# Transformer forward pass with four attention kinds, 256 tokens, width 1024

A Trainium2 kernel in raw Bass, and a series of changes to it. Each change is traced through the code, then its result is given.

The kernel carries 256 tokens of width 1024 through a gated linear attention block, a stick-breaking attention block, their two MLPs, and two layers that join forgetting attention and retention with a convolution-gated feed-forward part. Weights arrive in chunks through six `raw` slots. For each chunk the scalar engine makes a rounded part in `whi` and the vector engine the remainder in `wlo`, three slots each, and the tensor engine multiplies with both and then raises `chunk_used`. PSUM is split into `acc`, four banks, and `ring`, four banks that GEMMs, scores and norms share in turn. All ordering between engines comes from hand-counted semaphores: a producer increments on its last instruction and a consumer waits for a running total.

## The inputs

The reference program's inputs, by name, type and shape:

~~~text
x: float32 [1, 256, 1024]
gla_w_in: float32 [1, 1024, 3088]
gla_w_a2: float32 [1, 16, 512]
gla_b_a: float32 [1, 512]
gla_norm_g: float32 [1, 256]
gla_w_o: float32 [1, 1024, 1024]
kv_w: float32 [1024, 2048]
sb_w_q: float32 [1, 1024, 1024]
sb_w_o: float32 [1, 1024, 1024]
mlp_w_up: float32 [2, 1024, 4096]
mlp_w_down: float32 [2, 4096, 1024]
ln_g: float32 [2, 2, 1024]
ln_b: float32 [2, 2, 1024]
p_2: float32 [2, 1, 256, 256]
attn_norm_w_2: float32 [2, 1024]
w_in_2: float32 [2, 1024, 3592]
forget_bias_2: float32 [2, 8]
w_out_2: float32 [2, 1024, 1024]
ffn_norm_w_2: float32 [2, 1024]
w_up_2: float32 [2, 1024, 5632]
conv_w_2: float32 [2, 3, 2816]
conv_b_2: float32 [2, 2816]
w_down_2: float32 [2, 2816, 1024]
ple_norm_w_2: float32 [2, 1024]
w_ple_gate_2: float32 [2, 1024, 1024]
w_ple_proj_2: float32 [2, 256, 1024]
final_norm_w_2: float32 [1024]
~~~

## The kernel

This version passes the check below. Parts that the changes do not touch are left out, as marked.

~~~python
import concourse.bass as bass
from concourse import mybir
from contextlib import ExitStack
import numpy as np
S = 256
D = 1024
NT = D // 128
FF = 4096
FF2 = 2816
DEPTH = 2
CW = 2048
N_UP = FF // 256
N_FF = FF2 // 256
FT = FF2 // 128
ALPHA = (2.0 * DEPTH) ** 0.25
LN_EPS, RMS_EPS = 1e-5, 1e-6
GN_EPS = LN_EPS
GLA_H, SB_H, FOX_H, RET_H = 4, 16, 8, 8
GLA_SCALE = 128 ** -0.5
C_GLA_IN = 0
C_GLA_O = C_GLA_IN + 12
C_MLP = [C_GLA_O + 4, 0]
C_SB_IN = C_MLP[0] + 2 * N_UP
C_SB_O = C_SB_IN + 12
# ... lines 25 to 27 left out
C_IN = [C_B2 + PER_B2 * n for n in range(DEPTH)]
C_OUT = [c + 14 for c in C_IN]
C_FFN = [c + 18 for c in C_IN]
C_PROJ = [c + 3 * N_FF for c in C_FFN]
C_GATE = [c + 1 for c in C_PROJ]
N_CHUNKS = C_B2 + PER_B2 * DEPTH
RAW, SPLIT = 6, 3
AHEAD = 2
FREE = dict(gla_in=0, mlp0=12, sb_in=12 + N_UP, mlp1=24 + N_UP, in0=24 + 2 * N_UP, in1=38 + 2 * N_UP)
ZERO = dict(mlp0=0, mlp1=1, ffn0=2, ffn1=3)
H_OF = {1: 0, 2: 4, 3: 8, 5: 12, 7: 16, 11: 18}
PV = dict(ln_g=0, ln_b=32, b_a=64, gla_g=68, attn_w=70, ffn_w=86, ple_w=102, fin_w=118, conv_w=126,
          conv_b=126 + 6 * FT)
NPV = 126 + 8 * FT
CONST = dict(ident=0, ones=128, blk=384, tri=512, neg=640, perm=768, scan=896, mask=1152, cos=1536, sin=1792, eps=2048)
NCONST = 2050
def build_program(nc, xT, wstream, wa1, wa2, wf, fbias, pT, params, consts, decay, out):
    f32, f32r = mybir.dt.float32, mybir.dt.float32r
    ALU, ACT = mybir.AluOpType, mybir.ActivationFunctionType
    ctx = ExitStack()
    with ctx:
        def sb(name, shape, dt=f32):
            return ctx.enter_context(nc.sbuf_tensor(name, shape, dt))
        def sem(name):
            return ctx.enter_context(nc.semaphore(name))
# ... lines 53 to 91 left out
        def wide(ap, n):
            return ap.unsqueeze(1).to_broadcast([ap.shape[0], n, ap.shape[1]])
        def pair(t, j):
            return t[:, 2 * j:2 * j + 2, :]
        def two(ap):
            return ap.rearrange("p (t s) -> p t s", t=2)
        acc = ctx.enter_context(nc.psum_tensor("acc", [128, NT, S], f32))
        ring = ctx.enter_context(nc.psum_tensor("ring", [128, 4, 512], f32))
        def bank(i):
            return ring[:, i, :]
        def acc_bank(i):
            return acc[:, 2 * i:2 * i + 2, :].rearrange("p t s -> p (t s)")
        def in_bank(j):
            return j if j < 4 else j % 2
# ... lines 106 to 141 left out
            def sync(self, ins):
                self.need(self.mark(ins))
        block = ctx.enter_context(nc.Block())
        @block.sync
        def _(sp):
# ... lines 147 to 159 left out
            sp.wait_ge(out_in, 4 * 16)
        def split_hi(act, c, m=0):
            if c >= N_CHUNKS:
                return
            act.wait_ge(raw_in[c % RAW], m * 16 + 16 * (c // RAW + 1))
            if c >= SPLIT:
                act.wait_ge(chunk_used, m * RAW + (c - SPLIT + 1))
            act.copy(whi[:, c % SPLIT, :], raw[:, c % RAW, :]).then_inc(hi_made, 1)
        def split_lo(dve, c, m=0):
            if c >= N_CHUNKS:
                return
            dve.wait_ge(hi_made, m * RAW + (c + 1))
            if c >= SPLIT:
                dve.wait_ge(chunk_used, m * RAW + (c - SPLIT + 1))
            dve.tensor_tensor(wlo[:, c % SPLIT, :], raw[:, c % RAW, :], whi[:, c % SPLIT, :].bitcast(f32),
                              ALU.subtract).then_inc(lo_made, 1)
        @block.tensor
        def _(pe):
# ... lines 178 to 181 left out
            def gemm(c, b, x_need=None, tokens_out=False, m=0):
                pe.wait_ge(lo_made, m * RAW + (c + 1))
                wh, wl = whi[:, c % SPLIT, :], wlo[:, c % SPLIT, :]
                outs = [bank(b)[:, t * 256:t * 256 + 256] for t in range(2)]
                if x_need is not None:
                    for k in range(NT):
                        if k % 2 == 0:
                            pe.wait_ge(x_made, 4 * x_need + k // 2 + 1)
                        for t in range(2):
                            w = slice(k * 256 + t * 128, k * 256 + t * 128 + 128)
                            mm = three(outs[t], wh[:, w], wl[:, w], xhi[:, k, :], xlo[:, k, :], k == 0 and t == 0,
                                       k == NT - 1, skip_group_check=True)
                    mm.then_inc(chunk_used, 1)
                    return
                for t in range(2):
                    for k in range(NT):
                        if tokens_out:
                            tok, w = slice(t * 128, t * 128 + 128), slice(k * 256, k * 256 + 256)
                            mm = three(outs[t], xhi[:, k, tok], xlo[:, k, tok], wh[:, w], wl[:, w], k == 0, k == NT - 1)
                        else:
                            w = slice(k * 256 + t * 128, k * 256 + t * 128 + 128)
                            mm = three(outs[t], wh[:, w], wl[:, w], xhi[:, k, :], xlo[:, k, :], k == 0, k == NT - 1)
                mm.then_inc(chunk_used, 1)
            def down(c, s, m=0, last=False):
                pe.wait_ge(lo_made, m * RAW + (c + 1))
                for k in range(2):
                    for t in range(NT):
# ... lines 209 to 211 left out
                        if last and k == 1 and t % 2 and t < NT - 1:
                            mm.then_inc(acc_done, 1)
                mm.then_inc(chunk_used, 1)
            def sums(src, made, base, o, done):
                for t in range(NT):
# ... lines 217 to 220 left out
            def layer_norm(n):
                sums(y, y_made, 4 * n, bank(0)[:, 0:S], mean_done)
                sums(sq, sq_made, 4 * n, bank(1)[:, 0:S], var_done)
            def squares_sum(n, o):
                pe.wait_ge(sq_summed, n + 1)
                pe.matmul(o, ones, sq[:, 0, :], start=True, stop=True).then_inc(var_done, 1)
            def ple_projection(c, L):
                pe.wait_ge(lo_made, c + 1)
                pe.wait_ge(p_lo, L + 1)
                for j in range(4):
                    pe.wait_ge(y_made, 4 * (6 + 3 * L) + j + 1)
                    for k in range(2):
                        for t in (2 * j, 2 * j + 1):
                            w = slice(k * D + t * 128, k * D + t * 128 + 128)
                            mm = three(acc[:, t, :], whi[:, c % SPLIT, w], wlo[:, c % SPLIT, w], hhi[:, 2, k, :],
                                       hlo[:, 2, k, :], k == 0 and t % 2 == 0, k == 1, skip_group_check=True)
                mm.then_inc(chunk_used, 1)
            def product(c, x_need):
                for j in range(4):
                    gemm(c + j, j, x_need if j == 0 else None)
            def product_by_rows(c0, X, before_high, after_first):
                for j in range(4):
# ... lines 243 to 245 left out
                    for half in range(2):
                        if j == 0 and half and before_high is not None:
                            pe.wait_ge(*before_high)
                        for k in range(2):
                            for t in range(4 * half, 4 * half + 4):
# ... lines 251 to 254 left out
                                if j == 3 and k == 1 and t % 2 and t < NT - 1:
                                    mm.then_inc(out_done, 1)
                    mm.then_inc(chunk_used, 1)
                    if j == 0 and after_first is not None:
                        after_first()
# ... lines 260 to 280 left out
            def ffn(L, x_need):
                c0, b = C_FFN[L], N_FF * L
                gemm(c0, 0, x_need)
                squares_sum(3 * L + 1, bank(3)[:, 0:S])
                gemm(c0 + 1, 1)
                pe.wait_ge(acc_zero, ZERO[f"ffn{L}"] + 1)
                pe.wait_ge(rs_made, 4 + 3 * L + 2)
                with pe.Fori(0, (N_FF - 1) // 2) as m:
                    for i in range(1, 3):
                        ca = c0 + 3 * i - 1
                        pe.wait_ge(a_copied, m * 2 + (b + i))
                        gemm(ca, 2 * (i % 2), m=m)
                        pe.wait_ge(prod_made, m * 2 + (b + i))
                        gemm(ca + 1, 2 * (i % 2) + 1, m=m)
                        pe.wait_ge(prod_lo, m * 2 + (b + i))
                        down(ca + 2, (i - 1) % 2, m=m)
                pe.wait_ge(prod_lo, b + N_FF)
                down(c0 + 3 * N_FF - 1, (N_FF - 1) % 2, last=True)
# ... lines 299 to 323 left out
            for h in range(GLA_H):
                pe.wait_ge(g_kend, h + 1)
                for t in range(2):
                    mm = pe.transpose(ring[:, t, h * 128:h * 128 + 128], kT[:, 4 + h, t * 128:t * 128 + 128], ident)
            mm.then_inc(g_ktd, 1)
            pe.wait_ge(g_dec, 1)
            for t in range(2):
                tok = slice(t * 128, t * 128 + 128)
                for h in range(GLA_H):
                    mm = pe.matmul(ring[:, 2 + t, h * 128:h * 128 + 128], kT[:, h, tok], qT[:, h, tok],
                                   start=True, stop=True)
                mm.then_inc(g_attd, 1)
            pe.wait_ge(g_ktc, 1)
            keT = two(yf[:, 0:1024])
            for n in range(3):
                r = slice(64 * (n % 2), 64 * (n % 2) + 64)
                if n == 1:
                    pe.wait_ge(g_attc, 2)
                if n == 2:
                    pe.wait_ge(g_st, 1)
                for h in range(GLA_H):
                    mm = pe.matmul(bank(2 * (n % 2) + h // 2)[:, (h % 2) * 256:(h % 2) * 256 + 256],
                                   keT[r, n // 2, h * 128:h * 128 + 128], v[r, n // 2, h * 256:h * 256 + 256],
                                   start=True, stop=True)
                mm.then_inc(g_ud, 1)
            pe.wait_ge(g_attm, 2)
            pe.wait_ge(g_st, 3)
            attm = two(sqf[:, 1024:2048])
            def variance(h):
                pe.wait_ge(g_sq, h + 1)
                if h >= 2:
                    pe.wait_ge(g_rs, h - 1)
                for e in range(2):
                    mm = pe.matmul(bank(2 + h % 2)[:, 0:256], ones, kT[:, 2 * h + e, :],
                                   start=(e == 0), stop=(e == 1))
                mm.then_inc(g_var, 1)
            for h in range(GLA_H):
                for e in range(2):
                    ec = h * 256 + e * 128
                    for t in range(2):
                        pe.matmul(acc[:, 2 * h + e, t * 128:t * 128 + 128], v[:, t, ec:ec + 128],
                                  attm[:, t, h * 128:h * 128 + 128], start=True, stop=False, skip_group_check=True)
                        for n in (2 * t, 2 * t + 1):
                            if n:
                                sc = (n - 1) * 1024 + ec
                                mm = pe.matmul(acc[:, 2 * h + e, n * 64:n * 64 + 64], misc[:, sc:sc + 128],
# ... lines 370 to 374 left out
            variance(GLA_H - 1)
            product_by_rows(C_GLA_O, 1, (g_rs, GLA_H), None)
            layer_norm(0)
            mlp(0, 2)
            layer_norm(1)
            wide_product(C_SB_IN, 12, FREE["sb_in"], 3, range(4, 8), {})
            for i in range(SB_H + 4):
                if i < SB_H:
                    h = i
                    if h >= 4:
                        pe.wait_ge(s_w, h - 3)
                    scores(bank(h % 4), kT[head(h), h // 2, :], qT[head(h), h // 2, :]).then_inc(s_z, 1)
                if 0 <= i - 2 < SB_H:
                    h = i - 2
# ... lines 389 to 392 left out
                    pe.matmul(b[:, 256:384], tri, L[:, 256:384], start=False, stop=True,
                              skip_group_check=True).then_inc(s_lw, 1)
                if 0 <= i - 4:
                    h = i - 4
                    pe.wait_ge(s_wm, h + 1)
                    values(h // 2, h, h * 64, sqf[:, (h % 3) * 384:(h % 3) * 384 + 384]).then_inc(s_o, 1)
            product(C_SB_O, 4)
            layer_norm(2)
            mlp(1, 5)
            layer_norm(3)
            for L in range(DEPTH):
                X = 6 + 4 * L
                def forget_logits():
                    if L == 0:
                        pe.wait_ge(wf_made, 1)
                    for k in range(NT):
                        mm = pe.matmul(acc[0:FOX_H, 0, :], wf_sb[:, L, k, :], hT[:, k, :], start=(k == 0),
                                       stop=(k == NT - 1))
                    mm.then_inc(f_log, 1)
                def scale_column():
                    pe.wait_ge(rs_made, 4 + 3 * L + 1)
                    for t in range(2):
                        mm = pe.matmul(acc[:, 4, t:t + 1], rs1[:, t * 128:t * 128 + 128], ident[:, 0:1],
                                       start=(t == 0), stop=True, skip_group_check=True)
                    mm.then_inc(r_col_done, 1)
                def rotate(n):
                    pe.wait_ge(gemm_free, FREE[f"in{L}"] + 8 + 2 * n)
                    if n == 0:
                        pe.wait_ge(r_col_copied, L + 1)
                    else:
                        pe.wait_ge(r_rdy, 2 * L + 1)
                    for t in range(4, NT):
# ... lines 425 to 427 left out
                def fox_step(i):
                    done = FOX_H * L
                    if i < FOX_H:
                        h, b = i, bank(2)
                        if h == 0:
                            pe.wait_ge(f_cum, L + 1)
                            pe.wait_ge(gemm_free, FREE[f"in{L}"] + 4)
                        else:
                            pe.wait_ge(f_mx, done + h)
                        q, k, nc_h = qT[head(h), h // 2, :], kT[head(h), h // 2, :], y[0:FOX_H, h, :]
                        pe.matmul(b[:, 0:128], q[:, 0:128], k[:, 0:128], start=True, stop=False, skip_group_check=True)
                        pe.matmul(b[:, 128:384], q[:, 128:256], k, start=False, stop=False, skip_group_check=True)
                        pe.matmul(b[:, 0:128], ones[0:FOX_H, :], nc_h[:, 0:128], start=False, stop=False,
                                  skip_group_check=True)
                        pe.matmul(b[:, 128:384], ones[0:FOX_H, :], nc_h, start=False, stop=True,
                                  skip_group_check=True).then_inc(f_z, 1)
                    if 0 <= i - 1 < FOX_H:
                        h = i - 1
                        b, P = bank(3), sqf[:, (h % 3) * 384:(h % 3) * 384 + 384]
                        pe.wait_ge(f_p, done + h + 1)
                        if h >= 1:
                            pe.wait_ge(f_tc, done + h)
                        pe.transpose(b[:, 0:128], P[:, 0:128], ident)
                        pe.transpose(b[:, 128:256], P[:, 128:256], ident)
                        pe.transpose(b[:, 256:384], P[:, 256:384], ident).then_inc(f_td, 1)
                    if 0 <= i - 2:
                        h = i - 2
                        if h == 0:
                            pe.wait_ge(gemm_free, FREE[f"in{L}"] + 6)
                        pe.wait_ge(f_tc, done + h + 1)
                        values(h // 2, h, h * 64,
                               sqf[:, 1152 + (h % 2) * 384:1536 + (h % 2) * 384]).then_inc(f_o, 1)
                for j in range(14):
                    if j >= 4:
                        pe.wait_ge(gemm_free, FREE[f"in{L}"] + (j - 3 if j < 6 else j - 1))
                    gemm(C_IN[L] + j, in_bank(j), X if j == 0 else None, j in (4, 5, 10, 11))
                    if j == 0:
                        forget_logits()
                    if j == 1:
                        squares_sum(3 * L, acc[:, 7, :])
                    if j == 3:
                        scale_column()
                    if j >= 4:
                        fox_step(j - 4)
                    if j in (8, 10):
                        rotate((j - 8) // 2)
                for i in range(RET_H + 2):
                    if i < RET_H:
                        h, t = i, 4 + i // 2
                        if h == 0:
                            pe.wait_ge(f_mx, FOX_H * (L + 1))
                            pe.wait_ge(r_rdy, 2 * L + 2)
                        if h == 1:
# ... lines 481 to 483 left out
                        if h >= 4:
                            pe.wait_ge(r_m, RET_H * L + h - 3)
                        scores(bank((2 + h) % 4), kT[head(h), t, :], qT[head(h), t, :]).then_inc(r_s, 1)
                    if i >= 2:
                        h = i - 2
# ... lines 489 to 511 left out
        def _(act):
# ... lines 513 to 523 left out
            def squares(n, src, made, base):
                for j in range(4):
                    act.wait_ge(made, base + j + 1)
                    act.activation(pair(sq, j), pair(src, j), ACT.Square).then_inc(sq_made, 1)
            def power(r, psum, scale, eps):
                own.sync(act.activation(r, psum, ACT.Ln, bias=eps_col[eps], scale=scale))
                return act.activation(r, r, ACT.Exp, scale=-0.5)
            def inverse_root(n, psum, eps):
                act.wait_ge(var_done, n + 1)
                power(rs1, psum, 1 / D, eps).then_inc(rs_made, 1)
            def ln_part(n):
                squares(n, y, yc_made, 4 * n)
# ... lines 536 to 541 left out
            def squares_of_h(n):
                squares(4 + n, hT, y_made, 4 * (4 + n))
            def evacuate(c, n, dest, between):
                for j in range(n):
                    split_hi(act, c + j + AHEAD)
                    act.wait_ge(chunk_used, c + j + 1)
                    d, func, scale = dest(j)
                    if func is None:
# ... lines 550 to 559 left out
            def mlp(n):
                c0, free, h0 = C_MLP[n], FREE[f"mlp{n}"], N_UP * n
                def hidden(c, i, m=0):
                    s = i % 3
                    act.wait_ge(chunk_used, m * RAW + (c + 1))
                    act.activation(pair(qT, s), two(bank(s)), ACT.Relu).then_inc(gemm_free, 1)
                    act.wait_ge(gemm_free, m * 3 + (free + i + 1))
# ... lines 567 to 576 left out
            def ffn(L):
                c0, b = C_FFN[L], N_FF * L
                def gelu(i, m=0):
                    s = i % 2
                    act.wait_ge(conv_made, m * 2 + (b + i + 1))
                    act.activation(kf[:, 1024 + s * 512:1536 + s * 512], kf[:, s * 512:s * 512 + 512],
                                   ACT.Gelu).then_inc(gelu_made, 1)
                def high(i, m=0):
                    s = i % 2
                    act.wait_ge(prod_made, m * 2 + (b + i + 1))
                    act.copy(hhi[:, s, :, :], two(gf[:, s * 512:s * 512 + 512])).then_inc(prod_hi, 1)
                split_hi(act, c0 + AHEAD)
                inverse_root(4 + 3 * L + 1, bank(3)[:, 0:S], RMS_EPS)
                split_hi(act, c0 + 1 + AHEAD)
                gelu(0)
                high(0)
                with act.Fori(0, (N_FF - 1) // 2) as m:
                    for i in range(1, 3):
                        ca = c0 + 3 * i - 1
                        split_hi(act, ca + AHEAD, m)
                        split_hi(act, ca + 1 + AHEAD, m)
                        gelu(i, m)
                        split_hi(act, ca + 2 + AHEAD, m)
                        high(i, m)
                split_hi(act, c0 + 3 * N_FF - 1 + AHEAD)
# ... lines 602 to 624 left out
            def gla_dest(j):
                if j < 4:
                    return pair(qT if j < 2 else kT, j % 2), None, None
                if j < 8:
                    return v_part(j - 4), None, None
# ... lines 630 to 632 left out
            act.wait_ge(g_ktd, 1)
            own.mark(act.copy(yf[:, 0:512], ring[:, 0, :]))
            act.copy(yf[:, 512:1024], ring[:, 1, :]).then_inc(g_ktc, 1)
            for t in range(2):
                act.wait_ge(g_attd, t + 1)
                act.copy(sqf[:, 1024 + t * 512:1536 + t * 512], ring[:, 2 + t, :]).then_inc(g_attc, 1)
            split_hi(act, C_GLA_O + AHEAD)
            def squares_of_o(h):
                act.wait_ge(g_od, h + 1)
                act.activation(pair(kT, h), pair(acc, h), ACT.Square).then_inc(g_sq, 1)
            def inverse_root_of_o(h):
                act.wait_ge(g_var, h + 1)
                power(rs[:, h * 256:h * 256 + 256], bank(2 + h % 2)[:, 0:256], 1 / 256, RMS_EPS).then_inc(g_rs, 1)
            def high_of_o(h):
                act.wait_ge(h_made, H_OF[1] + h + 1)
                act.copy(pair(xhi, h), pair(y, h)).then_inc(xh_made, 1)
            for i in range(GLA_H + 3):
                if i < GLA_H:
                    squares_of_o(i)
                if 0 <= i - 1 < GLA_H:
                    inverse_root_of_o(i - 1)
                if 0 <= i - 3:
                    high_of_o(i - 3)
            for j in range(1, 4):
                split_hi(act, C_GLA_O + j + AHEAD)
            ln_part(0)
            x_high(2, lambda j: pair(hT, j), from_h(2))
# ... lines 660 to 692 left out
            ln_part(3)
            for L in range(DEPTH):
                X = 6 + 4 * L
                if L:
                    act.wait_ge(p_lo, L)
                act.dma_start(two(gf[:, 1024:1536]), pT[L]).then_inc(p_in, 16)
                if L == 0:
                    for j in range(4):
                        weighted_high(0, "attn_w", 0, j)
                squares_of_h(3 * L)
                split_hi(act, C_IN[L] + AHEAD)
                inverse_root(4 + 3 * L, acc[:, 7, :], RMS_EPS)
                def forget_ln():
                    act.wait_ge(f_logit, L + 1)
                    own.sync(act.activation(cum[:, 0, :], cum[:, 1, :], ACT.Abs, bias=fb_sb[:, L:L + 1]))
                    own.sync(act.activation(cum[:, 0, :], cum[:, 0, :], ACT.Exp, scale=-1.0))
                    act.activation(cum[:, 0, :], cum[:, 0, :], ACT.Ln, bias=1.0).then_inc(f_ln, 1)
                def p_high():
                    act.wait_ge(p_in, 16 * (L + 1))
                    act.copy(hhi[:, 2, :, :], two(gf[:, 1024:1536])).then_inc(p_hi, 1)
                forget_ln()
                for j in (1, 2):
                    split_hi(act, C_IN[L] + j + AHEAD)
                act.wait_ge(r_col_done, L + 1)
                act.copy(r_col[:, :], acc[:, 4, 0:2]).then_inc(r_col_copied, 1)
                for j in (3, 4):
                    split_hi(act, C_IN[L] + j + AHEAD)
                def v_evacuate(j, part):
                    act.wait_ge(chunk_used, C_IN[L] + j + 1)
                    act.wait_ge(gemm_free, FREE[f"in{L}"] + j)
                    act.wait_ge(r_col_copied, L + 1)
                    dest, b = v_part(part), bank(in_bank(j))
                    own.mark(act.activation(dest[:, 0, :], b[:, 0:256], ACT.Copy, scale=r_col[:, 0:1]))
                    act.activation(dest[:, 1, :], b[:, 256:512], ACT.Copy, scale=r_col[:, 1:2]).then_inc(gemm_free, 1)
                for j in range(4, 14):
                    i = j - 4
                    if j in (4, 5, 10, 11):
                        v_evacuate(j, j - 4 if j < 6 else j - 8)
                    split_hi(act, C_IN[L] + j + 1 + AHEAD)
                    if 1 <= i <= FOX_H:
                        h = i - 1
# ... lines 734 to 737 left out
                    if i < FOX_H:
                        h = i
                        P = sqf[:, (h % 3) * 384:(h % 3) * 384 + 384]
# ... lines 741 to 750 left out
                load_exp_ln()
                act.wait_ge(chunk_used, C_IN[L] + 14)
                for j in range(2):
                    act.wait_ge(f_o, FOX_H * L + 4 * j + 4)
# ... lines 755 to 761 left out
                for j in range(2):
                    act.wait_ge(r_var, 2 * L + j + 1)
                    power(rs[:, j * 512:j * 512 + 512], acc_bank(2 + j), 1 / 64, GN_EPS).then_inc(r_rs, 1)
                split_hi(act, C_OUT[L] + 1 + AHEAD)
                for j in range(2):
                    act.wait_ge(h_made, H_OF[X + 1] + j + 1)
                    act.copy(pair(xhi, 2 + j), pair(y, 2 + j)).then_inc(xh_made, 1)
                for j in (2, 3):
                    split_hi(act, C_OUT[L] + j + AHEAD)
                act.wait_ge(chunk_used, C_OUT[L] + 4)
                for j in range(4):
                    weighted_high(3 * L + 1, "ffn_w", 8 * L, j)
# ... lines 774 to 782 left out
                for j in range(4):
                    if 1 <= j < 3:
                        split_hi(act, C_GATE[L] + j + AHEAD)
                    if j == 3 and L + 1 < DEPTH:
                        act.wait_ge(chunk_used, C_GATE[L] + 4)
                        for i in range(2):
                            weighted_high(3 * L + 3, "attn_w", 8 * L + 8, i)
# ... lines 790 to 800 left out
        def _(dve):
# ... lines 802 to 809 left out
            def zero_acc(s, n):
                dve.wait_ge(s, n)
                dve.memset(acc[:, :, :], 0.0).then_inc(acc_zero, 1)
            def residual(j, psum):
                dve.scalar_tensor_tensor(pair(y, j), pair(hT, j), ALPHA, psum, ALU.mult, ALU.add).then_inc(y_made, 1)
            def layer_norm(n, X):
                dve.wait_ge(y_made, 4 * n + 4)
                dve.wait_ge(mean_done, n + 1)
                for j in range(4):
                    dve.scalar_tensor_tensor(pair(y, j), wide(bank(0)[:, 0:S], 2), -1 / D, pair(y, j), ALU.mult,
                                             ALU.add).then_inc(yc_made, 1)
                dve.wait_ge(yc_made, 4 * n + 4)
                dve.wait_ge(rs_made, n + 1)
                for j in range(4):
                    own.sync(dve.tensor_tensor(pair(y, j), pair(y, j), wide(rs1, 2), ALU.mult))
                    for t in (2 * j, 2 * j + 1):
                        ins = dve.tensor_scalar(hT[:, t, :], y[:, t, :], par("ln_g", 8 * n + t), par("ln_b", 8 * n + t),
                                                ALU.mult, ALU.add)
                    ins.then_inc(y_made if X is None else h_made, 1)
                    for i in ([j - 1] if j else []) + ([3] if j == 3 else []):
                        if X is None:
                            weighted_low(6, "attn_w", 0, [i])
                        else:
                            x_low(X, lambda i: pair(hT, i), [i])
            def weighted_low(X, w, i0, js=range(4)):
                for j in js:
                    dve.wait_ge(xh_made, 4 * X + j + 1)
                    for t in (2 * j, 2 * j + 1):
                        ins = dve.scalar_tensor_tensor(xlo[:, t, :], hT[:, t, :], par(w, i0 + t),
                                                       xhi[:, t, :].bitcast(f32), ALU.mult, ALU.subtract)
                    ins.then_inc(x_made, 1)
            def sum_squares(n):
                dve.wait_ge(sq_made, 4 * (4 + n) + 4)
                own.sync(dve.tensor_tensor(sq[:, 0:4, :], sq[:, 0:4, :], sq[:, 4:8, :], ALU.add))
                own.sync(dve.tensor_tensor(sq[:, 0:2, :], sq[:, 0:2, :], sq[:, 2:4, :], ALU.add))
                dve.tensor_tensor(sq[:, 0, :], sq[:, 0, :], sq[:, 1, :], ALU.add).then_inc(sq_summed, 1)
# ... lines 846 to 851 left out
            def mlp(n):
                c0, free, h0 = C_MLP[n], FREE[f"mlp{n}"], N_UP * n
                def hidden(i, m=0):
                    s = i % 3
                    dve.wait_ge(gemm_free, m * 3 + (free + i + 1))
                    dve.tensor_tensor(pair(kT, s), pair(qT, s), pair(qT, s), ALU.mult).then_inc(hid_sq, 1)
                    dve.wait_ge(hid_sq, m * 3 + (h0 + i + 1))
                    dve.wait_ge(hid_hi, m * 3 + (h0 + i + 1))
# ... lines 860 to 869 left out
                split_lo(dve, c0 + 2 * N_UP - 1 + AHEAD)
            def rows_ready(inst, c, j):
                if j < 3:
                    dve.wait_ge(out_done, 3 * inst + j + 1)
                else:
                    dve.wait_ge(chunk_used, c + 4)
            def acc_ready(inst, c, j):
                if j < 3:
                    dve.wait_ge(acc_done, 3 * inst + j + 1)
                else:
                    dve.wait_ge(chunk_used, c + 1)
            def ffn(L):
                c0, b = C_FFN[L], N_FF * L
                pads = qf[:, 0:1032].rearrange("p (a s) -> p a s", a=4)[:, :, 0:2]
                own.sync(dve.memset(pads, 0.0))
                def a_part(c, i, m=0):
                    s = i % 2
                    dve.wait_ge(chunk_used, m * RAW + (c + 1))
                    pad = qf[:, s * 516:s * 516 + 516].rearrange("p (t s) -> p t s", t=2)
                    dve.tensor_tensor(pad[:, :, 2:258], two(bank(2 * s)), wide(rs1, 2), ALU.mult).then_inc(a_copied, 1)
                def conv(i, m=0):
                    s = i % 2
                    dve.wait_ge(a_copied, m * 2 + (b + i + 1))
                    for step in range(3):
                        for t in range(2):
                            o = kf[:, s * 512 + t * 256:s * 512 + t * 256 + 256]
                            at = s * 516 + t * 258 + 2 - step
                            tile = m * 4 + (2 * i + t)
                            w = pv[:, bass.ds(tile + (PV["conv_w"] + (3 * L + 2 - step) * FT), 1)]
                            if step == 0:
                                bias = pv[:, bass.ds(tile + (PV["conv_b"] + L * FT), 1)]
                                ins = dve.tensor_scalar(o, qf[:, at:at + 256], w, bias, ALU.mult, ALU.add)
                            else:
                                ins = dve.scalar_tensor_tensor(o, qf[:, at:at + 256], w, o, ALU.mult, ALU.add)
                        ins.then_inc(conv_step if step < 2 else conv_made, 1)
                        if step < 2:
                            dve.wait_ge(conv_step, m * 4 + (2 * (b + i) + step + 1))
                def gated(c, i, m=0):
                    s = i % 2
                    dve.wait_ge(gelu_made, m * 2 + (b + i + 1))
                    a = two(kf[:, 1024 + s * 512:1536 + s * 512])
                    dve.tensor_tensor(a, a, wide(rs1, 2), ALU.mult).then_inc(gelu_scaled, 1)
                    dve.wait_ge(gelu_scaled, m * 2 + (b + i + 1))
                    dve.wait_ge(chunk_used, m * RAW + (c + 1))
                    dve.tensor_tensor(gf[:, s * 512:s * 512 + 512], kf[:, 1024 + s * 512:1536 + s * 512],
                                      bank(2 * s + 1), ALU.mult).then_inc(prod_made, 1)
                def low(i, m=0):
                    s = i % 2
                    dve.wait_ge(prod_made, m * 2 + (b + i + 1))
                    dve.wait_ge(prod_hi, m * 2 + (b + i + 1))
                    dve.tensor_tensor(hlo[:, s, :, :], two(gf[:, s * 512:s * 512 + 512]), hhi[:, s, :, :].bitcast(f32),
                                      ALU.subtract).then_inc(prod_lo, 1)
                split_lo(dve, c0 + AHEAD)
                dve.wait_ge(rs_made, 4 + 3 * L + 2)
                a_part(c0, 0)
                conv(0)
                split_lo(dve, c0 + 1 + AHEAD)
                gated(c0 + 1, 0)
                low(0)
                with dve.Fori(0, (N_FF - 1) // 2) as m:
                    for i in range(1, 3):
                        ca = c0 + 3 * i - 1
                        split_lo(dve, ca + AHEAD, m)
                        a_part(ca, i, m)
                        conv(i, m)
                        split_lo(dve, ca + 1 + AHEAD, m)
                        gated(ca + 1, i, m)
                        split_lo(dve, ca + 2 + AHEAD, m)
                        low(i, m)
                split_lo(dve, c0 + 3 * N_FF - 1 + AHEAD)
# ... lines 940 to 968 left out
            for h in range(GLA_H):
                dve.tensor_tensor(kT[:, 4 + h, :], kT[:, h, :], y[:, h, :], ALU.mult).then_inc(g_kend, 1)
            split_lo(dve, 6 + AHEAD)
            dve.wait_ge(g_exp, 3)
            dve.wait_ge(g_kend, GLA_H)
            own.mark(dve.scalar_tensor_tensor(qf[:, 0:1024], qf[:, 0:1024], GLA_SCALE, sqf[:, 0:1024], ALU.mult, ALU.mult))
            dve.tensor_tensor(kf[:, 0:1024], kf[:, 0:1024], sqf[:, 1024:2048], ALU.mult).then_inc(g_dec, 1)
            for c in range(7, 12):
                split_lo(dve, c + AHEAD)
            for n in range(3):
                dve.wait_ge(g_ud, n + 1)
                for h in range(GLA_H):
                    u = bank(2 * (n % 2) + h // 2)[:, (h % 2) * 256:(h % 2) * 256 + 256]
                    at = n * 1024 + h * 256
                    if n == 0:
                        ins = dve.tensor_copy(misc[:, at:at + 256], u)
                    else:
                        d = sqf[:, h * 256 + n * 64 + 63:h * 256 + n * 64 + 64]
                        ins = dve.scalar_tensor_tensor(misc[:, at:at + 256], misc[:, at - 1024:at - 768], d, u,
                                                       ALU.mult, ALU.add)
                ins.then_inc(g_st, 1)
                dve.wait_ge(g_st, n + 1)
            split_lo(dve, C_GLA_O + AHEAD)
            for h in range(GLA_H):
                dve.wait_ge(g_rs, h + 1)
                own.sync(dve.tensor_tensor(pair(y, h), pair(acc, h), wide(rs[:, h * 256:h * 256 + 256], 2), ALU.mult))
                for e in range(2):
                    t = 2 * h + e
# ... lines 997 to 1003 left out
            def after_product(c, n):
                for j in range(4):
                    split_lo(dve, c + j + AHEAD)
                    dve.wait_ge(chunk_used, c + j + 1)
                    residual(j, two(bank(j)))
            def after_mlp(n):
# ... lines 1010 to 1034 left out
            mlp(1)
            after_mlp(1)
            layer_norm(3, None)
            def add_to_h(j, psum):
                dve.tensor_tensor(pair(hT, j), pair(hT, j), psum, ALU.add).then_inc(y_made, 1)
            for L in range(DEPTH):
                X = 6 + 4 * L
                if L:
                    weighted_low(X, "attn_w", 8 * L, (2, 3))
                    split_lo(dve, C_IN[L] - 1 + AHEAD)
                sum_squares(3 * L)
                split_lo(dve, C_IN[L] + AHEAD)
                dve.wait_ge(rs_made, 4 + 3 * L + 1)
                dve.wait_ge(f_log, L + 1)
                dve.tensor_tensor(cum[:, 1, :], acc[0:FOX_H, 0, :], rs1[0:FOX_H, :], ALU.mult).then_inc(f_logit, 1)
                def scaled(j, dest, scale=1.0):
                    dve.wait_ge(chunk_used, C_IN[L] + j + 1)
                    if j in (6, 12):
                        dve.wait_ge(gemm_free, FREE[f"in{L}"] + j)
                    dve.scalar_tensor_tensor(dest, two(bank(in_bank(j))), scale, wide(rs1, 2), ALU.mult,
                                             ALU.mult).then_inc(gemm_free, 1)
                scaled(0, pair(qT, 0), 0.125)
                split_lo(dve, C_IN[L] + 1 + AHEAD)
                dve.wait_ge(f_ln, L + 1)
                own.sync(dve.tensor_scalar(cum[:, 1, :], cum[:, 1, :], fb_sb[:, L:L + 1], 0.0, ALU.add, ALU.min))
                own.sync(dve.tensor_tensor(cum[:, 1, :], cum[:, 1, :], cum[:, 0, :], ALU.subtract))
                own.sync(dve.tensor_tensor_scan(cum[:, 2, :], cst[0:FOX_H, CONST["ones"]:CONST["ones"] + S], cum[:, 1, :],
                                                0.0, ALU.mult, ALU.add))
                dve.scalar_tensor_tensor(y[0:FOX_H, :, :], wide(cum[:, 2, :], FOX_H), -1.0,
                                         ident[0:FOX_H, 0:FOX_H].unsqueeze(2).to_broadcast([FOX_H, FOX_H, S]),
                                         ALU.mult, ALU.mult).then_inc(f_cum, 1)
                scaled(1, pair(qT, 1), 0.125)
                for j in (2, 3):
                    split_lo(dve, C_IN[L] + j + AHEAD)
                    scaled(j, pair(kT, j - 2))
                split_lo(dve, C_IN[L] + 4 + AHEAD)
                def rotary(n):
                    t, turned = (kT if n else qT)[:, 4:8, :], gT[:, 0:4, :]
                    dve.wait_ge(r_rot, 2 * L + n + 1)
                    own.mark(dve.tensor_tensor(t, t, wide(cosT, 4), ALU.mult))
                    own.sync(dve.tensor_tensor(turned, acc[:, 4:8, :], wide(sinT, 4), ALU.mult))
                    dve.tensor_tensor(t, t, turned, ALU.add).then_inc(r_rdy, 1)
                for j in range(4, 14):
                    h, st = j - 4, stat[:, (j - 4) % 4, :]
                    P = sqf[:, (h % 3) * 384:(h % 3) * 384 + 384]
# ... lines 1080 to 1126 left out
                dve.wait_ge(r_yc, 2 * L + 2)
                for j in range(2):
                    r, t = rs[:, j * 512:j * 512 + 512], yf[:, 1024 + j * 512:1536 + j * 512]
                    dve.wait_ge(r_rs, 2 * L + j + 1)
                    own.sync(dve.tensor_tensor(t, t, r, ALU.mult))
                    dve.wait_ge(silu_made, 2 * L + j + 1)
                    dve.tensor_tensor(t, t, gf[:, j * 512:j * 512 + 512], ALU.mult).then_inc(h_made, 1)
                    x_low(X + 1, lambda i: pair(y, i), [2 + j])
                split_lo(dve, C_OUT[L] + 1 + AHEAD)
                zero_acc(x_made, 4 * (X + 1) + 4)
                split_lo(dve, C_OUT[L] + 2 + AHEAD)
                for j in range(4):
                    rows_ready(L + 1, C_OUT[L], j)
                    add_to_h(j, two(bank(j)))
                weighted_low(X + 2, "ffn_w", 8 * L)
                split_lo(dve, C_OUT[L] + 3 + AHEAD)
                sum_squares(3 * L + 1)
                ffn(L)
                for j in range(4):
                    acc_ready(ZERO[f"ffn{L}"], C_FFN[L] + 3 * N_FF - 1, j)
                    add_to_h(j, pair(acc, j))
                weighted_low(X + 3, "ple_w", 8 * L)
                split_lo(dve, C_PROJ[L] + AHEAD)
                sum_squares(3 * L + 2)
                for j in range(4):
                    if j < 3:
                        split_lo(dve, C_GATE[L] + j + AHEAD)
                    if j == 0:
                        dve.wait_ge(rs_made, 4 + 3 * L + 3)
                    dve.wait_ge(chunk_used, C_GATE[L] + j + 1)
                    dve.tensor_tensor(pair(kT, j), two(bank(j)), wide(rs1, 2), ALU.mult).then_inc(z_scaled, 1)
                    if j == 3 and L + 1 < DEPTH:
                        weighted_low(X + 4, "attn_w", 8 * L + 8, (0, 1))
                    dve.wait_ge(sig_made, 4 * L + j + 1)
                    own.sync(dve.tensor_tensor(pair(kT, j), pair(kT, j), pair(acc, j), ALU.mult))
                    add_to_h(j, pair(kT, j))
            final_norm()
        @block.gpsimd
        def _(pool):
            own = Own(pool, pool_own)
            for t in range(2):
                pool.wait_ge(g_attc, t + 1)
                a = sqf[:, 1024 + t * 512:1536 + t * 512]
                own.sync(pool.affine_select(out=a, in_=a, compare_op=ALU.is_ge, fill=0.0, base=0,
# ... lines 1171 to 1186 left out
def _tiles(a, n=None):
    return np.ascontiguousarray(a.reshape(-1, 128, a.shape[-1]).transpose(1, 0, 2))
# ... lines 1189 to 1220 left out
    def c(a):
        return np.asarray(a).reshape(-1, 128).T
# ... lines 1223 to 1225 left out
def _constants():
# ... lines 1227 to 1234 left out
    parts = dict(ident=p == f, ones=np.ones((128, 256)), blk=p // 64 == f // 64, tri=-(p >= f).astype(float),
                 neg=-np.ones((128, 128)), perm=perm, scan=scan,
                 mask=np.concatenate([causal, np.zeros((128, 128)), causal], axis=1), cos=np.cos(ang), sin=np.sin(ang),
                 eps=np.tile([LN_EPS, RMS_EPS], (128, 1)))
# ... lines 1239 to 1246 left out
def kernel(**inputs):
# ... lines 1248 to 1263 left out
    aps = {n: nc.dram_tensor(n, a.shape, mybir.dt.from_np(a.dtype), kind="ExternalInput").ap() for n, a in arrays.items()}
    aps["out"] = nc.dram_tensor("out", (128, NT, S), mybir.dt.float32, kind="ExternalOutput").ap()
# ... lines 1266 to 1269 left out
~~~

## The check

Each version is built for the chip and then run in the instruction-level simulator with its race detector on. The run must end, and the outputs must be finite and agree with the reference within bounds. A version can fail by a data race (a PSUM bank conflict among them), a semaphore race, a deadlock, NaN or inf, wrong values, a read of memory that it has not written, or a refusal by the build. The simulator fills memory that was never written with NaN and refuses most reads of bytes that still belong to an earlier tile.

## Change 1, to the kernel above

~~~diff
--- before.py
+++ after.py
@@ -337,12 +337,10 @@
             keT = two(yf[:, 0:1024])
             for n in range(3):
                 r = slice(64 * (n % 2), 64 * (n % 2) + 64)
-                if n == 1:
-                    pe.wait_ge(g_attc, 2)
-                if n == 2:
-                    pe.wait_ge(g_st, 1)
+                if n:
+                    pe.wait_ge(g_st, n)
                 for h in range(GLA_H):
-                    mm = pe.matmul(bank(2 * (n % 2) + h // 2)[:, (h % 2) * 256:(h % 2) * 256 + 256],
+                    mm = pe.matmul(ring[:, h // 2, (h % 2) * 256:(h % 2) * 256 + 256],
                                    keT[r, n // 2, h * 128:h * 128 + 128], v[r, n // 2, h * 256:h * 256 + 256],
                                    start=True, stop=True)
                 mm.then_inc(g_ud, 1)
@@ -978,7 +976,7 @@
             for n in range(3):
                 dve.wait_ge(g_ud, n + 1)
                 for h in range(GLA_H):
-                    u = bank(2 * (n % 2) + h // 2)[:, (h % 2) * 256:(h % 2) * 256 + 256]
+                    u = ring[:, h // 2, (h % 2) * 256:(h % 2) * 256 + 256]
                     at = n * 1024 + h * 256
                     if n == 0:
                         ins = dve.tensor_copy(misc[:, at:at + 256], u)
@@ -1054,7 +1052,6 @@
                     dve.scalar_tensor_tensor(dest, two(bank(in_bank(j))), scale, wide(rs1, 2), ALU.mult,
                                              ALU.mult).then_inc(gemm_free, 1)
                 scaled(0, pair(qT, 0), 0.125)
-                split_lo(dve, C_IN[L] + 1 + AHEAD)
                 dve.wait_ge(f_ln, L + 1)
                 own.sync(dve.tensor_scalar(cum[:, 1, :], cum[:, 1, :], fb_sb[:, L:L + 1], 0.0, ALU.add, ALU.min))
                 own.sync(dve.tensor_tensor(cum[:, 1, :], cum[:, 1, :], cum[:, 0, :], ALU.subtract))
@@ -1136,7 +1133,10 @@
                 zero_acc(x_made, 4 * (X + 1) + 4)
                 split_lo(dve, C_OUT[L] + 2 + AHEAD)
                 for j in range(4):
-                    rows_ready(L + 1, C_OUT[L], j)
+                    if j < 3:
+                        dve.wait_ge(out_done, 3 * L + j + 1)
+                    else:
+                        dve.wait_ge(chunk_used, C_OUT[L] + 4)
                     add_to_h(j, two(bank(j)))
                 weighted_low(X + 2, "ffn_w", 8 * L)
                 split_lo(dve, C_OUT[L] + 3 + AHEAD)
~~~

The change keeps every GLA state product in `ring` banks 0 and 1 behind `g_st`, deletes one `split_lo` call in the vector engine's input projections, and waits for `out_done` at counts starting from `3 * L`. Two things are to be checked: whether every chunk that `gemm` consumes still gets its `split_lo` and `lo_made` increment, and whether `out_done` at `3 * L + j + 1` implies that this layer's `bank(j)` is complete.

`split_lo` adds one to `lo_made` per chunk, and `gemm` of chunk `c` waits for `c + 1`. The deleted call served chunk `C_IN[L] + 3`. In layer 0 the next call, for `C_IN[L] + 4`, lifts the count to `C_IN[L] + 4`, which is what `gemm` of chunk `C_IN[L] + 3` awaits. That product runs with a `wlo` slot still holding the remainder of chunk `C_IN[L]`. This fault spoils values in layer 0, and the `lo_made` increments that it loses leave waits unmet only later, in layer 1.

`product_by_rows` increments `out_done` only at `j == 3`, `k == 1` and `t` = 1, 3, 5, so three times per call. `product_by_rows(C_GLA_O, 1, (g_rs, GLA_H), None)` leaves it at 3 before the layers begin. Layer 0's waits for 1, 2 and 3 are therefore already met. The vector engine's last real hold is `split_lo(dve, C_OUT[L] + 2 + AHEAD)`, which needs `chunk_used` at `C_OUT[0] + 2`: two chunks of four. `add_to_h` then reads `ring` bank 0 while chunks 2 and 3 still write it, with nothing ordering the two engines. That race comes in mid-run.

Verdict: it fails with a data race.

Result: the version failed with a data race.

~~~text
PsumBankConflict: PSUM bank conflict (core 0): PE WRITE(ring) and the earlier DVE READ(ring) both use PSUM bank 4, partitions 0-31, and nothing orders them: the earlier instruction is DVE instruction #467 and engine PE is only synchronized with DVE instructions through #464. Two engines may not access one 2048-byte PSUM bank within the same 32-partition quadrant at the same time, reads included and whether or not their bytes overlap (here partitions 0-127 on DVE and 0-127 on PE): the bank is one single-ported RAM per partition and the hardware does not arbitrate. On trn2 the NEFF runs to completion and NRT reports TRAINIUM_NC_ERROR_TYPE_PSUM_COLLISION (NRT_EXEC_COMPLETED_WITH_ERR, code 1004), a colliding read can return corrupted data and a colliding Activation or DVE write is mostly dropped; measured for every pairing of a PE write, an Activation read or write and a DVE read or write in one block, clean across quadrants and across banks. Order the two with a semaphore wait, or put them on different banks. (neuron-cc's scheduler fences such pairs, in a pass concourse does not run; Tile serializes the accesses to each PSUM bank.)
[cut]
~~~

## Change 2, to the kernel above

~~~diff
--- before.py
+++ after.py
@@ -978,7 +978,7 @@
             for n in range(3):
                 dve.wait_ge(g_ud, n + 1)
                 for h in range(GLA_H):
-                    u = bank(2 * (n % 2) + h // 2)[:, (h % 2) * 256:(h % 2) * 256 + 256]
+                    u = ring[:, h // 2, (h % 2) * 256:(h % 2) * 256 + 256]
                     at = n * 1024 + h * 256
                     if n == 0:
                         ins = dve.tensor_copy(misc[:, at:at + 256], u)
~~~

The change makes the vector engine read each GLA state product from `ring` bank `h // 2` for all `n`, while the tensor engine's matmuls and waits stay as they were. Two things are to be checked: whether `u` names, for each `n`, the bank that the matmuls counted by `g_ud` wrote, and whether the wait on `g_st` at `n == 2` keeps those matmuls off banks still being read.

The matmuls write `bank(2 * (n % 2) + h // 2)`: banks 0 and 1 for n = 0, banks 2 and 3 for n = 1, banks 0 and 1 again for n = 2. Each n adds one to `g_ud`, and the vector engine waits for `n + 1`. Its `u` now names banks 0 and 1 every time. At n = 0 and n = 2 this matches. At n = 1 a `g_ud` of 2 reports banks 2 and 3, yet `u` reads banks 0 and 1, so the state would also take the wrong product.

At n = 2 the tensor engine waits only for `pe.wait_ge(g_st, 1)`, which the vector engine grants after its n = 0 copies. It may then follow n = 1 directly with n = 2 and write banks 0 and 1. The vector engine, released by `g_ud` at 2, reads bank 0 for n = 1, h = 0. It has not awaited `g_ud` at 3, and the tensor engine has not awaited `g_st` at 2. The read and the n = 2 writes in `ring` bank 0 are unordered, which is a data race.

Verdict: it fails with a data race.

Result: the version failed with a data race.

~~~text
PsumBankConflict: PSUM bank conflict (core 0): DVE READ(ring) and the earlier PE WRITE(ring) both use PSUM bank 4, partitions 0-31, and nothing orders them: the earlier instruction is PE instruction #614 and engine DVE is only synchronized with PE instructions through #612. Two engines may not access one 2048-byte PSUM bank within the same 32-partition quadrant at the same time, reads included and whether or not their bytes overlap (here partitions 0-127 on PE and 0-127 on DVE): the bank is one single-ported RAM per partition and the hardware does not arbitrate. On trn2 the NEFF runs to completion and NRT reports TRAINIUM_NC_ERROR_TYPE_PSUM_COLLISION (NRT_EXEC_COMPLETED_WITH_ERR, code 1004), a colliding read can return corrupted data and a colliding Activation or DVE write is mostly dropped; measured for every pairing of a PE write, an Activation read or write and a DVE read or write in one block, clean across quadrants and across banks. Order the two with a semaphore wait, or put them on different banks. (neuron-cc's scheduler fences such pairs, in a pass concourse does not run; Tile serializes the accesses to each PSUM bank.)
[cut]
~~~

## Change 3, to the kernel above

~~~diff
--- before.py
+++ after.py
@@ -337,12 +337,10 @@
             keT = two(yf[:, 0:1024])
             for n in range(3):
                 r = slice(64 * (n % 2), 64 * (n % 2) + 64)
-                if n == 1:
-                    pe.wait_ge(g_attc, 2)
-                if n == 2:
-                    pe.wait_ge(g_st, 1)
+                if n:
+                    pe.wait_ge(g_st, n)
                 for h in range(GLA_H):
-                    mm = pe.matmul(bank(2 * (n % 2) + h // 2)[:, (h % 2) * 256:(h % 2) * 256 + 256],
+                    mm = pe.matmul(ring[:, h // 2, (h % 2) * 256:(h % 2) * 256 + 256],
                                    keT[r, n // 2, h * 128:h * 128 + 128], v[r, n // 2, h * 256:h * 256 + 256],
                                    start=True, stop=True)
                 mm.then_inc(g_ud, 1)
@@ -351,10 +349,8 @@
             attm = two(sqf[:, 1024:2048])
             def variance(h):
                 pe.wait_ge(g_sq, h + 1)
-                if h >= 2:
-                    pe.wait_ge(g_rs, h - 1)
                 for e in range(2):
-                    mm = pe.matmul(bank(2 + h % 2)[:, 0:256], ones, kT[:, 2 * h + e, :],
+                    mm = pe.matmul(ring[:, 2 + h // 2, (h % 2) * 256:(h % 2) * 256 + 256], ones, kT[:, 2 * h + e, :],
                                    start=(e == 0), stop=(e == 1))
                 mm.then_inc(g_var, 1)
             for h in range(GLA_H):
@@ -402,7 +398,8 @@
             layer_norm(3)
             for L in range(DEPTH):
                 X = 6 + 4 * L
-                def forget_logits():
+                def norm_and_forget():
+                    squares_sum(3 * L, acc[:, 7, :])
                     if L == 0:
                         pe.wait_ge(wf_made, 1)
                     for k in range(NT):
@@ -462,10 +459,8 @@
                         pe.wait_ge(gemm_free, FREE[f"in{L}"] + (j - 3 if j < 6 else j - 1))
                     gemm(C_IN[L] + j, in_bank(j), X if j == 0 else None, j in (4, 5, 10, 11))
                     if j == 0:
-                        forget_logits()
-                    if j == 1:
-                        squares_sum(3 * L, acc[:, 7, :])
-                    if j == 3:
+                        norm_and_forget()
+                    if j == 2:
                         scale_column()
                     if j >= 4:
                         fox_step(j - 4)
@@ -642,7 +637,8 @@
                 act.activation(pair(kT, h), pair(acc, h), ACT.Square).then_inc(g_sq, 1)
             def inverse_root_of_o(h):
                 act.wait_ge(g_var, h + 1)
-                power(rs[:, h * 256:h * 256 + 256], bank(2 + h % 2)[:, 0:256], 1 / 256, RMS_EPS).then_inc(g_rs, 1)
+                power(rs[:, h * 256:h * 256 + 256], ring[:, 2 + h // 2, (h % 2) * 256:(h % 2) * 256 + 256], 1 / 256,
+                      RMS_EPS).then_inc(g_rs, 1)
             def high_of_o(h):
                 act.wait_ge(h_made, H_OF[1] + h + 1)
                 act.copy(pair(xhi, h), pair(y, h)).then_inc(xh_made, 1)
@@ -702,6 +698,7 @@
                 squares_of_h(3 * L)
                 split_hi(act, C_IN[L] + AHEAD)
                 inverse_root(4 + 3 * L, acc[:, 7, :], RMS_EPS)
+                split_hi(act, C_IN[L] + 1 + AHEAD)
                 def forget_ln():
                     act.wait_ge(f_logit, L + 1)
                     own.sync(act.activation(cum[:, 0, :], cum[:, 1, :], ACT.Abs, bias=fb_sb[:, L:L + 1]))
@@ -711,8 +708,7 @@
                     act.wait_ge(p_in, 16 * (L + 1))
                     act.copy(hhi[:, 2, :, :], two(gf[:, 1024:1536])).then_inc(p_hi, 1)
                 forget_ln()
-                for j in (1, 2):
-                    split_hi(act, C_IN[L] + j + AHEAD)
+                split_hi(act, C_IN[L] + 2 + AHEAD)
                 act.wait_ge(r_col_done, L + 1)
                 act.copy(r_col[:, :], acc[:, 4, 0:2]).then_inc(r_col_copied, 1)
                 for j in (3, 4):
@@ -978,7 +974,7 @@
             for n in range(3):
                 dve.wait_ge(g_ud, n + 1)
                 for h in range(GLA_H):
-                    u = bank(2 * (n % 2) + h // 2)[:, (h % 2) * 256:(h % 2) * 256 + 256]
+                    u = ring[:, h // 2, (h % 2) * 256:(h % 2) * 256 + 256]
                     at = n * 1024 + h * 256
                     if n == 0:
                         ins = dve.tensor_copy(misc[:, at:at + 256], u)
@@ -1044,6 +1040,7 @@
                     split_lo(dve, C_IN[L] - 1 + AHEAD)
                 sum_squares(3 * L)
                 split_lo(dve, C_IN[L] + AHEAD)
+                split_lo(dve, C_IN[L] + 1 + AHEAD)
                 dve.wait_ge(rs_made, 4 + 3 * L + 1)
                 dve.wait_ge(f_log, L + 1)
                 dve.tensor_tensor(cum[:, 1, :], acc[0:FOX_H, 0, :], rs1[0:FOX_H, :], ALU.mult).then_inc(f_logit, 1)
@@ -1054,7 +1051,6 @@
                     dve.scalar_tensor_tensor(dest, two(bank(in_bank(j))), scale, wide(rs1, 2), ALU.mult,
                                              ALU.mult).then_inc(gemm_free, 1)
                 scaled(0, pair(qT, 0), 0.125)
-                split_lo(dve, C_IN[L] + 1 + AHEAD)
                 dve.wait_ge(f_ln, L + 1)
                 own.sync(dve.tensor_scalar(cum[:, 1, :], cum[:, 1, :], fb_sb[:, L:L + 1], 0.0, ALU.add, ALU.min))
                 own.sync(dve.tensor_tensor(cum[:, 1, :], cum[:, 1, :], cum[:, 0, :], ALU.subtract))
~~~

The change keeps GLA state products in `ring` banks 0 and 1, gives each head's variance its own half bank without the `g_rs` wait, and moves `squares_sum`, `scale_column` and a chunk's splits earlier. Two things are to be checked: whether `variance` never writes a region that `power` has still to read, and whether the new order of `squares_sum`, `split_hi` and `split_lo` leaves no cycle of waits.

`2 + h // 2` is 2 for heads 0 and 1, so `variance(0)` and `variance(1)` fill the two halves of `ring[:, 2, :]`. Their columns, 0 to 255 and 256 to 511, are disjoint. The one wait in `variance(1)` is `g_sq` at 2. At `i == 1` the scalar engine issues `squares_of_o(1)`, which brings `g_sq` to 2, and only afterwards `inverse_root_of_o(0)`, whose `Ln` in `power` reads the first half of bank 2.

The tensor engine may therefore write the second half during that read. The Trainium skill's PSUM page states that a matmul write and a ScalarE read of one bank and quadrant collide even at different columns. `variance(1)` waits for no `g_rs`, so nothing orders the pair: a race without a shared byte, and harmful on a chip.

The moved projections form no circle. `sum_squares(3 * L)` precedes both `split_lo` calls, and the `split_hi` of chunk `C_IN[L] + 3` needs, apart from its `raw_in`, just the first GEMM's `chunk_used`. They also run after the GLA block, where the collision already stands.

Verdict: it fails with a data race.

Result: the version failed with a data race.

~~~text
PsumBankConflict: PSUM bank conflict (core 0): PE WRITE(ring) and the earlier Activation READ(ring) both use PSUM bank 6, partitions 0-31, and nothing orders them: the earlier instruction is Activation instruction #54 and engine PE is only synchronized with Activation instructions through #53. Two engines may not access one 2048-byte PSUM bank within the same 32-partition quadrant at the same time, reads included and whether or not their bytes overlap (here partitions 0-127 on Activation and 0-127 on PE): the bank is one single-ported RAM per partition and the hardware does not arbitrate. On trn2 the NEFF runs to completion and NRT reports TRAINIUM_NC_ERROR_TYPE_PSUM_COLLISION (NRT_EXEC_COMPLETED_WITH_ERR, code 1004), a colliding read can return corrupted data and a colliding Activation or DVE write is mostly dropped; measured for every pairing of a PE write, an Activation read or write and a DVE read or write in one block, clean across quadrants and across banks. Order the two with a semaphore wait, or put them on different banks. (neuron-cc's scheduler fences such pairs, in a pass concourse does not run; Tile serializes the accesses to each PSUM bank.)
[cut]
~~~

## Change 4, to the kernel above

~~~diff
--- before.py
+++ after.py
@@ -337,12 +337,10 @@
             keT = two(yf[:, 0:1024])
             for n in range(3):
                 r = slice(64 * (n % 2), 64 * (n % 2) + 64)
-                if n == 1:
-                    pe.wait_ge(g_attc, 2)
-                if n == 2:
-                    pe.wait_ge(g_st, 1)
+                if n:
+                    pe.wait_ge(g_st, n)
                 for h in range(GLA_H):
-                    mm = pe.matmul(bank(2 * (n % 2) + h // 2)[:, (h % 2) * 256:(h % 2) * 256 + 256],
+                    mm = pe.matmul(ring[:, h // 2, (h % 2) * 256:(h % 2) * 256 + 256],
                                    keT[r, n // 2, h * 128:h * 128 + 128], v[r, n // 2, h * 256:h * 256 + 256],
                                    start=True, stop=True)
                 mm.then_inc(g_ud, 1)
@@ -402,7 +400,8 @@
             layer_norm(3)
             for L in range(DEPTH):
                 X = 6 + 4 * L
-                def forget_logits():
+                def norm_and_forget():
+                    squares_sum(3 * L, acc[:, 7, :])
                     if L == 0:
                         pe.wait_ge(wf_made, 1)
                     for k in range(NT):
@@ -462,10 +461,8 @@
                         pe.wait_ge(gemm_free, FREE[f"in{L}"] + (j - 3 if j < 6 else j - 1))
                     gemm(C_IN[L] + j, in_bank(j), X if j == 0 else None, j in (4, 5, 10, 11))
                     if j == 0:
-                        forget_logits()
-                    if j == 1:
-                        squares_sum(3 * L, acc[:, 7, :])
-                    if j == 3:
+                        norm_and_forget()
+                    if j == 2:
                         scale_column()
                     if j >= 4:
                         fox_step(j - 4)
@@ -702,6 +699,7 @@
                 squares_of_h(3 * L)
                 split_hi(act, C_IN[L] + AHEAD)
                 inverse_root(4 + 3 * L, acc[:, 7, :], RMS_EPS)
+                split_hi(act, C_IN[L] + 1 + AHEAD)
                 def forget_ln():
                     act.wait_ge(f_logit, L + 1)
                     own.sync(act.activation(cum[:, 0, :], cum[:, 1, :], ACT.Abs, bias=fb_sb[:, L:L + 1]))
@@ -711,8 +709,7 @@
                     act.wait_ge(p_in, 16 * (L + 1))
                     act.copy(hhi[:, 2, :, :], two(gf[:, 1024:1536])).then_inc(p_hi, 1)
                 forget_ln()
-                for j in (1, 2):
-                    split_hi(act, C_IN[L] + j + AHEAD)
+                split_hi(act, C_IN[L] + 2 + AHEAD)
                 act.wait_ge(r_col_done, L + 1)
                 act.copy(r_col[:, :], acc[:, 4, 0:2]).then_inc(r_col_copied, 1)
                 for j in (3, 4):
@@ -978,7 +975,7 @@
             for n in range(3):
                 dve.wait_ge(g_ud, n + 1)
                 for h in range(GLA_H):
-                    u = bank(2 * (n % 2) + h // 2)[:, (h % 2) * 256:(h % 2) * 256 + 256]
+                    u = ring[:, h // 2, (h % 2) * 256:(h % 2) * 256 + 256]
                     at = n * 1024 + h * 256
                     if n == 0:
                         ins = dve.tensor_copy(misc[:, at:at + 256], u)
@@ -1044,6 +1041,7 @@
                     split_lo(dve, C_IN[L] - 1 + AHEAD)
                 sum_squares(3 * L)
                 split_lo(dve, C_IN[L] + AHEAD)
+                split_lo(dve, C_IN[L] + 1 + AHEAD)
                 dve.wait_ge(rs_made, 4 + 3 * L + 1)
                 dve.wait_ge(f_log, L + 1)
                 dve.tensor_tensor(cum[:, 1, :], acc[0:FOX_H, 0, :], rs1[0:FOX_H, :], ALU.mult).then_inc(f_logit, 1)
@@ -1054,7 +1052,6 @@
                     dve.scalar_tensor_tensor(dest, two(bank(in_bank(j))), scale, wide(rs1, 2), ALU.mult,
                                              ALU.mult).then_inc(gemm_free, 1)
                 scaled(0, pair(qT, 0), 0.125)
-                split_lo(dve, C_IN[L] + 1 + AHEAD)
                 dve.wait_ge(f_ln, L + 1)
                 own.sync(dve.tensor_scalar(cum[:, 1, :], cum[:, 1, :], fb_sb[:, L:L + 1], 0.0, ALU.add, ALU.min))
                 own.sync(dve.tensor_tensor(cum[:, 1, :], cum[:, 1, :], cum[:, 0, :], ALU.subtract))
~~~

The change computes every GLA state product in `ring` banks 0 and 1 behind `g_st`, and moves `squares_sum`, `scale_column` and one chunk's `split_hi` and `split_lo` earlier in the input projections. Two things are to be checked: whether the new order of `sq_summed`, `var_done`, `hi_made` and `lo_made` leaves no cycle of waits, and whether `g_st` at `n` shows that both banks have been read before they are rewritten.

`squares_of_h(3 * L)` raises `sq_made` first, and `sum_squares(3 * L)` stands before both `split_lo` calls. So `sq_summed` reaches `3 * L + 1`, and `squares_sum`, behind the GEMM of chunk `C_IN[L]`, lifts `var_done` to `3 * L + 5` for `inverse_root`. The scalar engine's `split_hi` of chunk `C_IN[L] + 3` then needs `chunk_used` at `C_IN[L] + 1`, which that GEMM gave. It raises `hi_made` to `C_IN[L] + 4`, and the moved `split_lo` passes. Only then come the waits for `f_log` and `f_logit`. `scale_column` needs `rs_made` at `3 * L + 5`, already raised by `inverse_root`. Every wait points backwards, so no circle forms.

`g_ktc` shows banks 0 and 1 copied out before n = 0. Matmuls and `u` both use bank `h // 2`, and `g_st` rises on the fourth read. VectorE's queue is strict FIFO by the Trainium skill's PSUM page, so `g_st` at n covers both banks of product n - 1. After the scores, banks 2 and 3 are not written again until `variance`, whose `g_sq` follows the scalar engine's attention copies.

Verdict: it passes the check.

Result: the version passed the check.

## Change 5, on top of change 4

~~~diff
--- before.py
+++ after.py
@@ -1133,11 +1133,13 @@
                 zero_acc(x_made, 4 * (X + 1) + 4)
                 split_lo(dve, C_OUT[L] + 2 + AHEAD)
                 for j in range(4):
-                    rows_ready(L + 1, C_OUT[L], j)
+                    if j < 3:
+                        dve.wait_ge(out_done, 3 * L + j + 1)
+                    else:
+                        dve.wait_ge(chunk_used, C_OUT[L] + 4)
                     add_to_h(j, two(bank(j)))
                 weighted_low(X + 2, "ffn_w", 8 * L)
                 split_lo(dve, C_OUT[L] + 3 + AHEAD)
-                sum_squares(3 * L + 1)
                 ffn(L)
                 for j in range(4):
                     acc_ready(ZERO[f"ffn{L}"], C_FFN[L] + 3 * N_FF - 1, j)
~~~

The change replaces `rows_ready` after the layer's output product with waits on `out_done` from `3 * L` and on `chunk_used`, and deletes the `sum_squares(3 * L + 1)` call before `ffn`. Two things are to be checked: whether `out_done` at `3 * L + j + 1` implies that this layer's `bank(j)` is complete, and whether `sq_summed` still reaches each count that `squares_sum` waits for, with that norm's sum in `sq`.

`product_by_rows` raises `out_done` at `j == 3`, `k == 1`, `t` = 1, 3, 5, so each call adds three. The GLA output product is one such call, and the counter stands at 3 when layer 0 starts. The version it starts from skipped those three through `rows_ready(L + 1, C_OUT[L], j)`. Now layer 0 waits for 1, 2 and 3, all reached long before. Ahead of that, `split_lo(dve, C_OUT[L] + 2 + AHEAD)` asks `chunk_used` for no more than `C_OUT[0] + 2`, which leaves chunks 2 and 3 outstanding. `add_to_h` on `bank(0)` therefore reads `ring` bank 0 while chunk 2 accumulates tiles 0 and 1 there, unordered.

Without `sum_squares(3 * L + 1)`, `sq_summed` stands at 1 in layer 0 when `ffn` calls `squares_sum(3 * L + 1, bank(3)[:, 0:S])`, which waits for 2. `inverse_root` then lacks `var_done` at 6, and the vector engine waits in `ffn` for `rs_made` at 6, before `sum_squares(3 * L + 2)`. That circle is a second fault, but the output product precedes `ffn`, so the bank race is met first.

Verdict: it fails with a data race.

Result: the version failed with a data race.

~~~text
PsumBankConflict: PSUM bank conflict (core 0): DVE READ(ring) and the earlier PE WRITE(ring) both use PSUM bank 4, partitions 0-31, and nothing orders them: the earlier instruction is PE instruction #5785 and engine DVE is only synchronized with PE instructions through #5767. Two engines may not access one 2048-byte PSUM bank within the same 32-partition quadrant at the same time, reads included and whether or not their bytes overlap (here partitions 0-127 on PE and 0-127 on DVE): the bank is one single-ported RAM per partition and the hardware does not arbitrate. On trn2 the NEFF runs to completion and NRT reports TRAINIUM_NC_ERROR_TYPE_PSUM_COLLISION (NRT_EXEC_COMPLETED_WITH_ERR, code 1004), a colliding read can return corrupted data and a colliding Activation or DVE write is mostly dropped; measured for every pairing of a PE write, an Activation read or write and a DVE read or write in one block, clean across quadrants and across banks. Order the two with a semaphore wait, or put them on different banks. (neuron-cc's scheduler fences such pairs, in a pass concourse does not run; Tile serializes the accesses to each PSUM bank.)
[cut]
~~~
